# A change to a kernel

A Trainium2 kernel in Tile. Each change is traced through the code before it is run; then its result is given, and at the end why.

## The inputs

From the reference program:

~~~python
D_MODEL = 1024
BATCH = 1
SEQ = 1024
DEPTH = 2
GRID_W = 64
ROPE_BASE = 10000.0
EPS = 1e-6
Q_BLOCK = 128
N_GROUPS = 4
GROUP_W = D_MODEL // N_GROUPS
MIX_W = N_GROUPS * GROUP_W
A_HEADS = 4
A_NOPE = 64
A_ROPE = 32
A_VDIM = GROUP_W // A_HEADS
A_Q_LORA = 192
A_KV_LORA = 128
A_COLS = A_Q_LORA + A_KV_LORA + A_ROPE
B_HEADS = 4
B_KV_HEADS = 2
B_HDIM = GROUP_W // B_HEADS
B_COLS = (B_HEADS + 2 * B_KV_HEADS) * B_HDIM
C_HEADS = 4
C_HDIM = GROUP_W // C_HEADS
C_NGROUPS = 2
C_STATE = 64
C_CHUNK = 128
C_XBC = GROUP_W + 2 * C_NGROUPS * C_STATE
C_COLS = GROUP_W + C_XBC + 2 * C_HEADS
D_HEADS = 4
D_HDIM = GROUP_W // D_HEADS
D_CHUNK = 64
D_QKV = 3 * GROUP_W
D_COLS = D_QKV + GROUP_W + 4 * D_HEADS
IN_COLS = A_COLS + B_COLS + C_COLS + D_COLS
CONV_W = 3
D_FF = 2816
FFN_CONV_W = 3
kernel_name = "bidir_hybrid_parallel_heads_mla_gqa_ssd_deltanet"
_drawn_inputs = setup_inputs
def setup_inputs(seed: int = 0) -> dict:
    key = jax.random.key(seed)
    ks = iter(jax.random.split(key, 40))
    nrm = lambda shape, scale: jax.random.normal(next(ks), shape, jnp.float32) * scale
    gain = lambda shape: 1.0 + nrm(shape, 0.05)
    log_a = lambda h: jnp.log(jax.random.uniform(next(ks), (DEPTH, 2, h), jnp.float32, 1.0, 16.0))
    def dt_bias(h):
        dt = jnp.exp(jax.random.uniform(next(ks), (DEPTH, 2, h), jnp.float32, math.log(1e-3), math.log(1e-1)))
        return dt + jnp.log(-jnp.expm1(-dt))
    return {
        "x": nrm((BATCH, SEQ, D_MODEL), 1.0),
        "pre_mix_norm": gain((DEPTH, D_MODEL)),
        "w_in": nrm((DEPTH, D_MODEL, IN_COLS), D_MODEL ** -0.5),
        "a_q_norm": gain((DEPTH, A_Q_LORA)),
        "a_w_uq": nrm((DEPTH, A_Q_LORA, A_HEADS * (A_NOPE + A_ROPE)), A_Q_LORA ** -0.5),
        "a_kv_norm": gain((DEPTH, A_KV_LORA)),
        "a_w_ukv": nrm((DEPTH, A_KV_LORA, A_HEADS * (A_NOPE + A_VDIM)), A_KV_LORA ** -0.5),
        "a_out_norm": gain((DEPTH, GROUP_W)),
        "b_q_norm": gain((DEPTH, B_HDIM)),
        "b_k_norm": gain((DEPTH, B_HDIM)),
        "b_out_norm": gain((DEPTH, GROUP_W)),
        "c_conv_w": nrm((DEPTH, CONV_W, C_XBC), CONV_W ** -0.5),
        "c_conv_b": nrm((DEPTH, C_XBC), 0.02),
        "c_a_log": log_a(C_HEADS),
        "c_dt_bias": dt_bias(C_HEADS),
        "c_d_skip": 1.0 + nrm((DEPTH, C_HEADS), 0.1),
        "c_out_norm": gain((DEPTH, GROUP_W)),
        "d_conv_w": nrm((DEPTH, CONV_W, D_QKV), CONV_W ** -0.5),
        "d_a_log": log_a(D_HEADS),
        "d_dt_bias": dt_bias(D_HEADS),
        "d_out_norm": gain((DEPTH, D_HDIM)),
        "w_out": nrm((DEPTH, MIX_W, D_MODEL), MIX_W ** -0.5),
        "post_mix_norm": gain((DEPTH, D_MODEL)),
        "pre_ffn_norm": gain((DEPTH, D_MODEL)),
        "f_w_in": nrm((DEPTH, D_MODEL, 2 * D_FF), D_MODEL ** -0.5),
        "f_conv_w": nrm((DEPTH, FFN_CONV_W, 2 * D_FF), FFN_CONV_W ** -0.5),
        "f_conv_b": nrm((DEPTH, 2 * D_FF), 0.02),
        "f_w_out": nrm((DEPTH, D_FF, D_MODEL), D_FF ** -0.5),
        "post_ffn_norm": gain((DEPTH, D_MODEL)),
    }
def setup_inputs(seed=0):
    import zlib
    import numpy as np
    out = dict(_drawn_inputs(seed))
    spreads = {}
    factors = {}
    for name, (base, spread) in spreads.items():
        noise = np.random.default_rng([zlib.crc32(name.encode()), seed]).standard_normal(out[name].shape)
        drawn = base * np.exp(spread * noise) if base else spread * noise
        out[name] = __import__('jax').numpy.asarray(drawn.astype(out[name].dtype))
    for name, factor in factors.items():
        out[name] = (out[name] * factor).astype(out[name].dtype)
    return out
~~~

## The kernel

This version passes the check below. Parts that the changes do not touch are left out, as marked.

~~~python
import math
from contextlib import ExitStack, contextmanager
import numpy as np
import concourse.bass as bass
import concourse.tile as tile
from concourse import mybir
from concourse.masks import make_identity
F32 = mybir.dt.float32
F32R = mybir.dt.float32r
I32 = mybir.dt.int32
BF16 = mybir.dt.bfloat16
AF = mybir.ActivationFunctionType
ALU = mybir.AluOpType
AX = mybir.AxisListType
PSUM = bass.MemoryType.PSUM
DRAM = bass.MemoryType.DRAM
EPS = 1e-6
IN_A, IN_B, IN_ZC, IN_XBC, IN_DT, IN_QKV, IN_ZD, IN_AB = 0, 352, 864, 1120, 1632, 1640, 2408, 2664
N_MASK = 8 * 128 + 2 * 64 + 2 * 64 + 64
N_ROPE = 8 * (32 + 32 + 64 + 64)
DM = 1024
L = 1024
NT = 8
NK = 8
D_FF = 2816
NFF = D_FF // 128
class Trunk:
    def __init__(self, tc, ctx):
        self.tc = tc
        self.nc = tc.nc
        self.ctx = ctx
        self.uid = 0
    def nm(self, s):
        self.uid += 1
        return f"{s}_{self.uid}"
    def pool(self, stack, name, bufs=1, **kw):
        return stack.enter_context(self.tc.tile_pool(name=name, bufs=bufs, reuse_waits="tile", **kw)
                                   if "space" not in kw else
                                   self.tc.tile_pool(name=name, bufs=bufs, **kw))
    def t(self, pool, shape, dt, tag, **kw):
        return pool.tile(shape, dt, tag=tag, name=self.nm(tag), **kw)
# ... lines 42 to 63 left out
    def load_rope_a(self):
        a = self.s2([128, 512], nm="ropeA")
        self.nc.gpsimd.dma_start(a, self.rope_src[:, 0:512])
        self.cosA = a[:, 0:256].rearrange("p (t c) -> p t c", t=8)
        self.sinA = a[:, 256:512].rearrange("p (t c) -> p t c", t=8)
    def load_rope_b(self):
        b = self.s4([128, 1024], nm="ropeB")
        self.nc.gpsimd.dma_start(b, self.rope_src[:, 512:1536])
        self.cosB = b[:, 0:512].rearrange("p (t c) -> p t c", t=8)
        self.sinB = b[:, 512:1024].rearrange("p (t c) -> p t c", t=8)
    def s4(self, shape, dt=F32, nm="s4"):
        return self.mem.tile(shape, dt, tag="s4", name=self.nm(nm), bufs=self.n4)
    def s2(self, shape, dt=F32, nm="s2"):
        return self.mem.tile(shape, dt, tag="s2", name=self.nm(nm), bufs=self.n2)
    def s1(self, shape, dt=F32, nm="s1"):
        return self.mem.tile(shape, dt, tag="s1", name=self.nm(nm), bufs=self.n1)
    @contextmanager
    def psum(self, **bufs):
        with self.tc.tile_pool(name=self.nm("ps"), bufs=1, space=PSUM, reuse_waits="tile") as pool:
            old = getattr(self, "ps", None), getattr(self, "psb", None)
            self.ps, self.psb = pool, bufs
            yield
            self.ps, self.psb = old
    def pst(self, tag, shape):
        return self.ps.tile(shape, F32, tag=tag, name=self.nm(tag), bufs=self.psb[tag])
    def p2(self, shape):
        return self.pst("p2", shape)
    def p1(self, shape):
        return self.pst("p1", shape)
    def pt(self, shape):
        return self.pst("pt", shape)
    def sc(self, shape):
        return self.pst("sc", shape)
    def split(self, hi, lo, src, eng=None):
        nc = self.nc
        nc.scalar.activation(out=hi, in_=src, func=AF.Copy)
        (eng or nc.vector).tensor_tensor(lo, src, hi.bitcast(F32), op=ALU.subtract)
# ... lines 101 to 116 left out
    def bcast_row(self, vec):
        g = self.s4([128, vec.shape[-1]], nm="gain")
        self.nc.sync.dma_start(g, vec.unsqueeze(0).to_broadcast([128, vec.shape[-1]]))
        return g
    def sumsq(self, src):
        ss = self.t(self.sml, [128, 1], F32, "ss")
        junk = self.mem.tile([128, DM], BF16, tag="s2", name=self.nm("junk"), bufs=self.n2)
        self.nc.scalar.activation(out=junk[:, :src.shape[-1]], in_=src, func=AF.Square, accum_out=ss)
        return ss
    def h_mov(self, p, k, h):
        return self.hT[p][h][k // 2][:, k % 2, :]
    def h_sta(self, p, k, i):
        return self.hT[p][i // 4][k // 2][:, k % 2, (i % 4) * 128:(i % 4 + 1) * 128]
    def prenorm(self, xt, gain):
        r = self.rstd(self.sumsq(xt), 1.0 / DM, EPS)
        hn = self.s4([128, DM], nm="hn")
        self.nc.vector.scalar_tensor_tensor(hn, xt, r, gain, op0=ALU.mult, op1=ALU.mult)
        return hn
# ... lines 135 to 167 left out
    def drain(self, gen):
        for _ in gen:
            pass
    def load_T(self, w, c0, eng=None):
        tiles = []
        for kh in range(2):
            raw = self.t(self.mem, [128, 4, 128], F32, "raw", bufs=5)
            self.nc.sync.dma_start(raw, w[kh * 512:(kh + 1) * 512, c0:c0 + 128].rearrange("(k p) c -> p k c", p=128))
            wh = self.mem.tile([128, 4, 128], F32R, tag="s2", name=self.nm("wh"), bufs=self.n2)
            wl = self.mem.tile([128, 4, 128], F32R, tag="s2", name=self.nm("wl"), bufs=self.n2)
# ... lines 178 to 190 left out
    def run_T(self, jobs, nxt, eng=None):
        prev = None
        for i, (w, c0, post) in enumerate(jobs):
            cur = nxt
            if i + 1 < len(jobs):
                nxt = self.load_T(*jobs[i + 1][:2], eng)
            pm = self.gemm_T(cur, i < 2)
            if prev:
                prev()
            prev = lambda post=post, pm=pm: post(pm)
            yield i
        prev()
        yield len(jobs)
    def ffn_first(self, l, P):
        self.ffn_w = self.load_T(P["f_w_in"][l], 0)
    def ffn(self, l, P, tail):
        nc = self.nc
        w_in, w_out = P["f_w_in"][l], P["f_w_out"][l]
        G = 2
        NG = NFF // G
# ... lines 211 to 217 left out
        def side(pm, fi):
            y = self.s4([128, L], nm="cy")
            self.conv(y, pm, *(cw[:, j, fi:fi + 1] for j in range(4)))
            return y
# ... lines 222 to 271 left out
        for i in self.run_T(jobs, self.ffn_w):
            gi, r = divmod(i, per)
            if r == 0 and gi < NG:
                for j in range(G):
                    load_out(gi * G + j)
            if r == 1 and 0 < gi < NG:
                for tk in range(NT):
                    out_tile(gi - 1, tk)
        self.drain(self.skew(NT, lambda i, _: out_tile(NG - 1, i), *tail()))
    def conv(self, y, p, w0, w1, w2, b=None):
        nc = self.nc
        n = p.shape[-1]
        if b is None:
            nc.scalar.activation(out=y, in_=p, func=AF.Copy, scale=w1)
        else:
            nc.scalar.activation(out=y, in_=p, func=AF.Identity, scale=w1, bias=b)
        nc.vector.scalar_tensor_tensor(y[:, 1:], p[:, :n - 1], w0, y[:, 1:], op0=ALU.mult, op1=ALU.add)
        nc.vector.scalar_tensor_tensor(y[:, :n - 1], p[:, 1:], w2, y[:, :n - 1], op0=ALU.mult, op1=ALU.add)
def shape_consts():
    t = np.arange(128)[:, None]
    i = np.arange(128)[None, :]
    rel = [t <= i, t >= i, t > i, t < i]
    same = (t // 64) == (i // 64)
    il = np.arange(64)[None, :]
    cols = rel + [r & same for r in rel]
    cols += [(t % 64) <= il, (t % 64) >= il]
    cols += [np.broadcast_to(t < 64, (128, 64)), np.broadcast_to(t >= 64, (128, 64)), np.ones((128, 64), bool)]
    masks = np.concatenate([np.asarray(c, np.float32) for c in cols], axis=1)
    rope = []
    for rot in (32, 64):
        row = np.repeat(np.arange(16), 64).astype(np.float32)
        col = np.tile(np.arange(64), 16).astype(np.float32)
        sec = rot // 2
        inv = np.float32(10000.0) ** (-np.arange(0, sec, 2, dtype=np.float32) / np.float32(sec))
        inv = inv.astype(np.float32)
        ar, ac = row[:, None] * inv, col[:, None] * inv
        ang = np.concatenate([ar, ar, ac, ac], axis=-1).astype(np.float32)
        sgn = np.tile(np.repeat(np.array([-1.0, 1.0], np.float32), rot // 4), 2)
        for tab in (np.cos(ang), np.sin(ang) * sgn):
            rope.append(tab.astype(np.float32).reshape(8, 128, rot).transpose(1, 0, 2).reshape(128, 8 * rot))
    return np.ascontiguousarray(masks), np.ascontiguousarray(np.concatenate(rope, axis=1))
def bc(ap, axis, n):
    ap = ap.unsqueeze(axis)
    shape = list(ap.shape)
    shape[axis] = n
    return ap.to_broadcast(shape)
class Mix(Trunk):
    def par(self, shape, tag):
        return self.mem.tile(shape, F32, tag="par_" + tag, name=self.nm(tag), bufs=1)
    def params(self, l, P):
        nc = self.nc
        ld = nc.gpsimd.dma_start
        self.cwc = self.par([128, 4, 4], "cwc")
        self.cwd = self.par([128, 3, 6], "cwd")
        for j in range(3):
            ld(self.cwc[:, j, :], P["c_conv_w"][l, j].rearrange("(f p) -> p f", p=128))
            ld(self.cwd[:, j, :], P["d_conv_w"][l, j].rearrange("(f p) -> p f", p=128))
        ld(self.cwc[:, 3, :], P["c_conv_b"][l].rearrange("(f p) -> p f", p=128))
        nc.vector.tensor_scalar(self.cwc, self.cwc, 0.5, None, op0=ALU.mult)
        nc.vector.tensor_scalar(self.cwd, self.cwd, 0.5, None, op0=ALU.mult)
        self.bias16 = self.par([128, 16], "b16")
        self.negA = self.par([128, 16], "negA")
        for t, c, d in ((self.bias16, "c_dt_bias", "d_dt_bias"), (self.negA, "c_a_log", "d_a_log")):
            for o, n in ((0, c), (8, d)):
                ld(t[:, o:o + 8], P[n][l].rearrange("d h -> (d h)").unsqueeze(0).to_broadcast([128, 8]))
        nc.scalar.activation(out=self.negA, in_=self.negA, func=AF.Exp)
        nc.vector.tensor_scalar(self.negA, self.negA, -1.0, None, op0=ALU.mult)
        self.dsk = self.par([128, 4], "dsk")
        ld(self.dsk, P["c_d_skip"][l].unsqueeze(0).to_broadcast([128, 4]))
        self.gcol = self.par([128, 3], "gcol")
        ld(self.gcol[:, 0:1], P["a_q_norm"][l, 0:128].unsqueeze(1))
        ld(self.gcol[0:64, 1:2], P["a_q_norm"][l, 128:192].unsqueeze(1))
        ld(self.gcol[:, 2:3], P["a_kv_norm"][l].unsqueeze(1))
        self.og = self.s4([128, 4, 256], nm="og")
        for i, n in enumerate(("a_out_norm", "b_out_norm", "c_out_norm")):
            ld(self.og[:, i, :], P[n][l].unsqueeze(0).to_broadcast([128, 256]))
        for h in range(4):
            ld(self.og[:, 3, h * 64:(h + 1) * 64], P["d_out_norm"][l].unsqueeze(0).to_broadcast([128, 64]))
        nc.vector.tensor_scalar(self.og[:, 3, :], self.og[:, 3, :], 0.5, None, op0=ALU.mult)
    def silu_inplace(self, y, th):
        nc = self.nc
        nc.scalar.activation(out=th, in_=y, func=AF.Tanh)
        nc.vector.scalar_tensor_tensor(y, th, 1.0, y, op0=ALU.add, op1=ALU.mult)
    def transposed(self, src, sink, n=128):
        for c in range(2):
            pt = self.pt([128, 4, 128])
            for t in range(4):
                self.nc.tensor.transpose(pt[:n, t, :], src(4 * c + t), self.ident)
            sink(c, pt[:n])
    def nat_load(self, w, pieces, eng=None):
        nc = self.nc
        n = sum(p[1] for p in pieces)
        st = 2 if n <= 256 else 1
        wt = []
        for k in range(0, NK, st):
            raw = self.t(self.mem, [128, st, 512 // st], F32, "raw", bufs=5)
            o = 0
            for c0, cn in pieces:
                nc.sync.dma_start(raw[:, :, o:o + cn], w[k * 128:(k + st) * 128, c0:c0 + cn].rearrange("(s p) c -> p s c", p=128))
                o += cn
            ww = self.s4([128, 2, st, 512 // st], F32R, "wn")
            self.split(ww[:, 0, :, :n], ww[:, 1, :, :n], raw[:, :, :n], eng)
            wt += [(ww[:, 0, s, :n], ww[:, 1, s, :n]) for s in range(st)]
        return wt
    def nat_step(self, wt, i, evac):
        n = wt[0][0].shape[-1]
        po = self.pt([128, 512])[:, :n]
        for k in range(NK):
            for a, b in ((0, 0), (0, 1), (1, 0)):
                self.nc.tensor.matmul(po, self.h_sta(a, k, i), wt[k][b], start=(k == 0 and a == 0 and b == 0), stop=(k == 7 and a == 1))
        evac(i, po)
    def begin(self, l, P):
        w = P["w_in"][l]
        dram = lambda n, s: self.dr.tile(s, F32, name=self.nm(n), tag=n)
        self.pa_d, self.pb_d, self.z_d = dram("pa_d", [L, 352]), dram("pb_d", [L, 512]), dram("z_d", [L, 512])
        self.k_d, self.v_d, self.qT_d = dram("k_d", [L, 256]), dram("v_d", [L, 256]), dram("qT_d", [2, 128, L])
        self.xs_d, self.bn_d, self.bt_d = dram("xs_d", [L, 256]), dram("bn_d", [L, 128]), dram("bt_d", [128, L])
        self.ct_d = dram("ct_d", [8, 128, 2, 128])
        self.params(l, P)
        self.gin = self.par([128, 8, 24], "gin")
        self.wA = self.nat_load(w, [(IN_A, 352), (IN_DT, 8), (IN_AB, 16)])
        self.kT, self.qT = [None, None], [None, None]
    def step_a(self, i):
        nc = self.nc
        def evac(i, po):
            e = self.s2([128, 512], nm="pa")
            nc.scalar.activation(out=e[:, :376], in_=po, func=AF.Copy)
            nc.gpsimd.tensor_copy(self.gin[:, i, :], e[:, 352:376])
            nc.sync.dma_start(self.pa_d[i * 128:(i + 1) * 128, :], e[:, :352])
        self.nat_step(self.wA, i, evac)
    def nats(self, l, P):
        nc = self.nc
        w = P["w_in"][l]
        def ev_b(i, po, o):
            e = self.s1([128, 256], nm="pb")
            nc.scalar.activation(out=e, in_=po, func=AF.Copy)
            nc.sync.dma_start(self.pb_d[i * 128:(i + 1) * 128, o:o + 256], e)
        def ev_z(i, po, o):
            th = self.s1([128, 256], nm="zth")
            nc.scalar.activation(out=th, in_=po, func=AF.Tanh, scale=0.5)
            nc.vector.scalar_tensor_tensor(th, th, 1.0, po, op0=ALU.add, op1=ALU.mult)
            nc.sync.dma_start(self.z_d[i * 128:(i + 1) * 128, o:o + 256], th)
        chunks = ((IN_B, ev_b, 0), (IN_B + 256, ev_b, 256), (IN_ZC, ev_z, 0), (IN_ZD, ev_z, 256))
        nxt = self.nat_load(w, [(chunks[0][0], 256)], nc.gpsimd)
        yield
        for j, (c0, ev, o) in enumerate(chunks):
            cur = nxt
            if j < 3:
                nxt = self.nat_load(w, [(chunks[j + 1][0], 256)], nc.gpsimd)
            for i in range(NT):
                self.nat_step(cur, i, lambda i, po: ev(i, po, o))
                yield
    def T_jobs(self, l, P):
        w = P["w_in"][l]
        jobs = []
        for typ, hp in ((1, 0), (0, 0), (1, 1), (0, 1), (2, 0), (2, 1)):
            jobs.append((w, IN_QKV + (typ * 2 + hp) * 128, lambda pm, typ=typ, hp=hp: self.d_tile(typ, hp, pm)))
        for j in (2, 3, 0, 1):
            jobs.append((w, IN_XBC + j * 128, lambda pm, j=j: self.c_tile(j, pm)))
        return jobs
    def d_tile(self, typ, hp, pm):
        nc = self.nc
        j = typ * 2 + hp
        y = self.s4([128, L], nm="dy")
        self.conv(y, pm, *(self.cwd[:, i, j:j + 1] for i in range(3)))
        th = self.s4([128, L], nm="dth")
        self.silu_inplace(y, th)
        nt = self.s4([128, 8, 128], nm="dnat")
        cols = lambda t: y[:, t * 128:(t + 1) * 128]
        dst = lambda d: d[:, hp * 128:hp * 128 + 128].rearrange("(t p) c -> p t c", p=128)
        if typ == 2:
            self.transposed(cols, lambda c, p: nc.scalar.activation(out=nt[:, 4 * c:4 * c + 4, :], in_=p, func=AF.Copy))
            nc.sync.dma_start(dst(self.v_d), nt)
            return
        def norm(c, p):
            sq = th[:, c * 512:(c + 1) * 512]
            p2 = p.rearrange("p t (h c) -> p (t h) c", h=2)
            nc.scalar.activation(out=sq.rearrange("p (a c) -> p a c", c=64), in_=p2, func=AF.Square)
            ss = self.t(self.sml, [128, 8], F32, "ss8")
            nc.vector.tensor_reduce(out=ss, in_=sq.rearrange("p (a c) -> p a c", c=64), axis=AX.X, op=ALU.add)
            r = self.rstd(ss, 1.0, 1e-6, 8)
            if typ == 0:
                nc.vector.tensor_scalar(r, r, 0.125, None, op0=ALU.mult)
            nc.vector.tensor_tensor(nt[:, 4 * c:4 * c + 4, :].rearrange("p t (h c) -> p (t h) c", h=2), p2, bc(r, 2, 64), op=ALU.mult)
        self.transposed(cols, norm)
        xT = self.s4([128, L], nm="xT")
        self.transposed(lambda t: nt[:, t, :], lambda c, p: nc.scalar.activation(
            out=xT[:, c * 512:(c + 1) * 512].rearrange("p (t c) -> p t c", t=4), in_=p, func=AF.Copy))
        if typ == 1:
            nc.sync.dma_start(dst(self.k_d), nt)
            self.kT[hp] = xT
        else:
            nc.sync.dma_start(self.qT_d[hp], xT)
            self.qT[hp] = xT
    def c_tile(self, j, pm):
        nc = self.nc
        y = self.s4([128, L], nm="cy")
        self.conv(y, pm, *(self.cwc[:, i, j:j + 1] for i in range(4)))
        th = self.s4([128, L], nm="cth")
        if j == 3:
            nc.scalar.activation(out=th, in_=y, func=AF.Tanh)
            for h in range(2):
                cs = slice(h * 512, (h + 1) * 512)
                ct = self.s4([128, 4, 2, 128], nm="CT")
                for g in range(2):
                    rows = slice(64 * g, 64 * g + 64)
                    v3 = lambda a: a[rows, cs].rearrange("p (t c) -> p t c", t=4)
                    nc.gpsimd.memset(ct[rows, :, 1 - g, :], 0.0)
                    nc.vector.scalar_tensor_tensor(ct[rows, :, g, :], v3(th), 1.0, v3(y), op0=ALU.add, op1=ALU.mult)
                nc.sync.dma_start(self.ct_d[4 * h:4 * h + 4].rearrange("t p g c -> p t g c"), ct)
            return
        self.silu_inplace(y, th)
        nt = self.s4([128, 8, 128], nm="cnat")
        self.transposed(lambda t: y[:, t * 128:(t + 1) * 128],
                        lambda c, p: nc.scalar.activation(out=nt[:, 4 * c:4 * c + 4, :], in_=p, func=AF.Copy))
        if j == 2:
            nc.sync.dma_start(self.bt_d, y)
            dst = self.bn_d
        else:
            dst = self.xs_d[:, j * 128:(j + 1) * 128]
        nc.sync.dma_start(dst.rearrange("(t p) c -> p t c", p=128), nt)
    def gates(self):
        nc = self.nc
        v = nc.vector
        x = self.s1([128, 8, 16])
        self.bt = self.par([128, 8, 8], "bt")
        src = self.gin
        v.tensor_tensor(x[:, :, 0:8], src[:, :, 0:8], bc(self.bias16[:, 0:8], 1, 8), op=ALU.add)
        v.tensor_tensor(x[:, :, 8:16], src[:, :, 16:24], bc(self.bias16[:, 8:16], 1, 8), op=ALU.add)
        nc.scalar.activation(out=self.bt, in_=src[:, :, 8:16], func=AF.Exp, scale=-1.0)
        v.tensor_scalar(self.bt, self.bt, 1.0, None, op0=ALU.add)
        v.reciprocal(self.bt, self.bt)
        m, s, q = (self.s1([128, 8, 16]) for _ in range(3))
        v.scalar_tensor_tensor(m, x, -1.0, x, op0=ALU.mult, op1=ALU.max)
        nc.scalar.activation(out=m, in_=m, func=AF.Exp, scale=-1.0)
        v.tensor_scalar(s, m, 2.0, None, op0=ALU.add)
        v.reciprocal(s, s)
        v.tensor_tensor(s, s, m, op=ALU.mult)
        v.tensor_tensor(m, s, s, op=ALU.mult)
        v.tensor_scalar(q, m, 1.0 / 17, None, op0=ALU.mult)
        for k in range(7, 0, -1):
            v.scalar_tensor_tensor(q, q, 1.0 / (2 * k + 1), m, op0=ALU.add, op1=ALU.mult)
        v.scalar_tensor_tensor(q, q, 1.0, s, op0=ALU.add, op1=ALU.mult)
        v.tensor_scalar(q, q, 2.0, None, op0=ALU.mult)
        self.dt = self.par([128, 8, 16], "dt")
        v.scalar_tensor_tensor(self.dt, x, 0.0, q, op0=ALU.max, op1=ALU.add)
        ag = self.par([128, 8, 16], "ag")
        v.tensor_tensor(ag, self.dt, bc(self.negA, 1, 8), op=ALU.mult)
        self.ag = ag
        pe = self.p1([128, 8, 8, 4])
        for kind in range(8):
            o = (kind // 4) * 8 + (kind % 2) * 4
            nc.tensor.matmul(pe[:, kind], self.mask[kind], ag[:, :, o:o + 4], start=True, stop=True)
        self.ex = self.par([128, 8, 8, 4], "ex")
        nc.scalar.activation(out=self.ex, in_=pe[:, :, :, :], func=AF.Exp)
        pg = self.p1([128, 3, 32])
        a4 = ag.rearrange("p t (k h) -> p t k h", k=4)
        for g in range(2):
            nc.tensor.matmul(pg[64 * g:64 * g + 64, 0, :], self.ones, a4[:, :, 0:2, 2 * g:2 * g + 2], start=True, stop=True)
        for hh in range(2):
            for cc in range(2):
                nc.tensor.matmul(pg[64 * hh:64 * hh + 64, 1 + cc, :], self.half[cc], a4[:, :, 2:4, hh::2], start=True, stop=True)
        ge = self.par([128, 3, 8, 2, 2], "ge")
        nc.scalar.activation(out=ge, in_=pg.rearrange("p a (t d h) -> p a t d h", t=8, d=2), func=AF.Exp)
        self.ge = ge
        gs = self.par([128, 16, 4], "gsc")
        es = self.par([128, 16, 4], "es")
        g = nc.gpsimd
        for cc in range(2):
            rows = slice(64 * cc, 64 * cc + 64)
            g.tensor_copy(es[rows, cc::2, :], self.ex[rows, 4, :, :])
            g.tensor_copy(gs[:, cc::2, 0:2], ge[:, 1 + cc, :, 0, :])
            for t in range(8):
                g.tensor_copy(es[rows, 15 - 2 * t - cc, :], self.ex[rows, 5, t, :])
                g.tensor_copy(gs[:, 15 - 2 * t - cc, 2:4], ge[:, 1 + cc, t, 1, :])
        self.gs, self.es = gs, es
    def mixer_c(self, o_d):
        nc = self.nc
        v, g = nc.vector, nc.gpsimd
        ex5 = self.ex
        Sin = [self.s4([128, 4, 2, 2, 64], nm="Sin") for _ in range(2)]
        S = lambda c, d: Sin[c // 4][:, c % 4, d]
        v.memset(S(0, 0), 0.0)
        v.memset(S(7, 1), 0.0)
        def load(c):
            xs = self.s1([128, 4, 64], nm="xs")
            nc.sync.dma_start(xs.rearrange("p h c -> p (h c)"), self.xs_d[c * 128:(c + 1) * 128, :])
            return xs
        def xc(xs, c, d):
            X = self.s1([128, 4, 64], nm="X")
            g.tensor_tensor(X, xs, bc(self.dt[:, c, 4 * d:4 * d + 4], 2, 64), op=ALU.mult)
            return X
# ... lines 564 to 571 left out
        for step in range(7):
# ... lines 573 to 575 left out
            for d, c, to in ((0, step, step + 1), (1, 7 - step, 6 - step)):
                xs, bn = cur[d]
                X = xc(xs, c, d)
# ... lines 579 to 586 left out
        def load_out(c):
            bt, cz, z = self.s1([128, 128], nm="bt"), self.s1([128, 2, 128], nm="cz"), self.s1([128, 4, 64], nm="zc")
            nc.sync.dma_start(bt, self.bt_d[:, c * 128:(c + 1) * 128])
            nc.sync.dma_start(cz, self.ct_d[c])
            nc.sync.dma_start(z.rearrange("p a b -> p (a b)"), self.z_d[c * 128:(c + 1) * 128, 0:256])
            return load(c), bt, cz, z
        nxt = load_out(0)
        for c in range(8):
# ... lines 595 to 605 left out
            for d in range(2):
                Xs.append(xc(xs, c, d))
                R = self.s2([128, 4, 128], nm="R")
# ... lines 609 to 611 left out
                E = self.s2([128, 2, 2, 128], nm="E")
# ... lines 613 to 633 left out
            v.scalar_tensor_tensor(yf, yf, r, self.og[:, 2, :], op0=ALU.mult, op1=ALU.mult)
            nc.sync.dma_start(o_d[c * 128:(c + 1) * 128, 512:768], yf)
            yield
    def d_prep(self):
        nc = self.nc
        v, g = nc.vector, nc.gpsimd
        self.ni_d = self.dr.tile([2, 8, 4, 2, 64, 64], F32, name=self.nm("ni_d"), tag="ni_d")
        self.u_d = self.dr.tile([2, 8, 4, 2, 2, 32, 32], F32, name=self.nm("u_d"), tag="u_d")
        self.x_d = self.dr.tile([2, 8, 4, 2, 32, 32], F32, name=self.nm("x_d"), tag="x_d")
        self.q_d = self.dr.tile([2, 8, 128, 256], F32, name=self.nm("q_d"), tag="q_d")
        self.kdc = self.par([128, 2, 8, 4], "kdc")
        v.tensor_tensor(self.kdc, self.ex[:, 6:8], self.bt.rearrange("p t (d h) -> p d t h", d=2), op=ALU.mult)
        for t in range(8):
            pd = self.p1([128, 2, 4, 64])
            R = self.s2([128, 2, 4, 64], nm="R")
            for d in range(2):
                g.tensor_tensor(R[:, d], bc(self.lmask[:, d], 1, 4), bc(self.ag[:, t, 8 + 4 * d:12 + 4 * d], 2, 64), op=ALU.mult)
                nc.tensor.matmul(pd[:, d], self.mask[6 + d], R[:, d], start=True, stop=True)
            E = self.s2([128, 2, 4, 64], nm="E")
            nc.scalar.activation(out=E, in_=pd, func=AF.Exp)
            for d in range(2):
                g.tensor_tensor(E[:, d], E[:, d], bc(self.lmask[:, d], 1, 4), op=ALU.mult)
                g.tensor_tensor(E[:, d], E[:, d], bc(self.bt[:, t, 4 * d:4 * d + 4], 2, 64), op=ALU.mult)
            pk = [self.p1([128, 2, 2, 64]) for _ in range(2)]
            for hp in range(2):
                for hh in range(2):
                    for cc in range(2):
                        o = t * 128 + 64 * cc
                        rows = slice(64 * hh, 64 * hh + 64)
                        for k, m in ((0, self.kT), (1, self.qT)):
                            nc.tensor.matmul(pk[hh][64 * cc:64 * cc + 64, hp, k, :], self.kT[hp][rows, o:o + 64], m[hp][rows, o:o + 64],
                                             start=True, stop=True)
            for d in range(2):
                nt, qt = self.s1([128, 4, 64], nm="Nt"), self.s1([128, 4, 64], nm="Qt")
                for k, dst in ((0, nt), (1, qt)):
                    for hh in range(2):
                        v.tensor_tensor(dst[:, hh::2, :], pk[hh][:, :, k, :], E[:, d, hh::2, :], op=ALU.mult)
                for cc in range(2):
                    nc.sync.dma_start(self.ni_d[d, t, :, cc].rearrange("h j i -> j h i"), nt[64 * cc:64 * cc + 64])
                nc.sync.dma_start(self.q_d[d, t], qt.rearrange("p a b -> p (a b)"))
            yield
    def d_inverse(self):
        nc = self.nc
        v, g = nc.vector, nc.gpsimd
        niv = self.ni_d.rearrange("d t h c (b j) (e i) -> (d t h c) b j e i", b=2, e=2)
        uv = self.u_d.rearrange("d t h c b j i -> (d t h c) b (j i)")
        xv = self.x_d.rearrange("d t h c j i -> (d t h c) (j i)")
        R, Rt = [], []
        tmp = self.s4([128, 1024], nm="itmp")
        for b in range(2):
            ni = self.s4([128, 32, 32], nm="ni")
            nc.sync.dma_start(ni, niv[:, b, :, b, :])
            nn = self.s4([128, 32, 32], nm="nn")
            nc.scalar.activation(out=nn[0:64], in_=ni[0:64], func=AF.Copy, scale=-1.0)
            nc.scalar.activation(out=nn[64:128], in_=ni[64:128].rearrange("p j i -> p i j"), func=AF.Copy, scale=-1.0)
            r = self.s4([128, 32, 32], nm="ri")
            rf = r.rearrange("p a b -> p (a b)")
            g.memset(rf, 0.0)
            g.memset(rf[:, ::33], 1.0)
            for i in range(1, 32):
                tv = tmp[:, :i * i].rearrange("p (a b) -> p a b", a=i)
                v.tensor_tensor(tv, r[:, :i, :i], bc(nn[:, :i, i], 1, i), op=ALU.mult)
                v.tensor_reduce(out=r[:, :i, i], in_=tv, axis=AX.X, op=ALU.add)
                yield
            R.append(r)
        for b in range(2):
            rt = self.s4([128, 32, 32], nm="rt")
            nc.scalar.activation(out=rt, in_=R[b].rearrange("p j i -> p i j"), func=AF.Copy)
            Rt.append(rt)
            nc.sync.dma_start(uv[0:64, b], R[b][0:64].rearrange("p j i -> p (j i)"))
            nc.sync.dma_start(uv[64:128, b], Rt[b][64:128].rearrange("p j i -> p (j i)"))
        nc.sync.dma_start(xv[0:64], Rt[0][0:64].rearrange("p j i -> p (j i)"))
        nc.sync.dma_start(xv[64:128], R[1][64:128].rearrange("p j i -> p (j i)"))
        NX, X = self.s4([128, 8, 4, 32], nm="NX"), self.s4([128, 8, 4, 32], nm="Xi")
        for d in range(2):
            for cc in range(2):
                o = cc * 64 + d * 32
                nc.sync.dma_start(NX[o:o + 32], self.ni_d[d, :, :, cc, d * 32:d * 32 + 32, (1 - d) * 32:(1 - d) * 32 + 32].rearrange("t h j i -> j (t h) i"))
                nc.sync.dma_start(X[o:o + 32], self.x_d[d, :, :, cc].rearrange("t h j i -> j t h i"))
        self.Et = [self.s1([128, 2, 4, 32], nm="Et") for _ in range(4)]
        for tp in range(4):
            pe = self.p1([128, 2, 4, 32])
            for t2 in range(2):
                t = 2 * tp + t2
                for h in range(4):
                    for d in range(2):
                        for cc in range(2):
                            ra = slice(cc * 64 + d * 32, cc * 64 + d * 32 + 32)
                            rb = slice(cc * 64 + (1 - d) * 32, cc * 64 + (1 - d) * 32 + 32)
                            nc.tensor.matmul(pe[rb, t2, h, :], NX[ra, t, h, :], X[ra, t, h, :], start=True, stop=True)
            nc.scalar.activation(out=self.Et[tp], in_=pe, func=AF.Copy)
            yield
    def d_full_inverse(self, t, d):
        nc = self.nc
        U = self.s1([128, 4, 64], nm="U")
# ... lines 729 to 744 left out
    def mixer_d(self, o_d):
# ... lines 746 to 748 left out
        def chunk_ops(t, d):
            U = self.d_full_inverse(t, d)
# ... lines 751 to 781 left out
        S = None
# ... lines 783 to 786 left out
        for s in range(16):
# ... lines 788 to 819 left out
            if s < 15:
                S = S2
            yield
            if s > 0:
                self.scan_out(Qt, Od, o_d, *outs[s - 1])
            if s < 14:
                d = s % 2
                t = s // 2 + 1
                chunk_ops(t if d == 0 else 7 - t, d)
            yield
        self.scan_out(Qt, Od, o_d, *outs[15])
        yield
    def scan_out(self, Qt, Od, o_d, s, S, vt, dc, qs):
        nc = self.nc
        v, g = nc.vector, nc.gpsimd
# ... lines 835 to 862 left out
        if s >= 8 and s % 2 == 1:
            for t in (s // 2, (15 - s) // 2):
                self.d_out(t, Od[t // 4][:, t % 4], o_d)
    def d_out(self, t, o, o_d):
        nc = self.nc
        v, g = nc.vector, nc.gpsimd
# ... lines 869 to 878 left out
        v.tensor_tensor(z, z, o, op=ALU.mult)
        nc.sync.dma_start(o_d[ck, 768:1024], z.rearrange("p a b -> p (a b)"))
    def attend(self, scale, nh, get_q, get_k, get_v, o_nat, passes, done=None):
        nc = self.nc
        v = nc.vector
        state = {}
        def scores(h, t):
# ... lines 886 to 889 left out
            K, Q = state["K"], state["Q"]
# ... lines 891 to 899 left out
        def weights(h, t, s, nm):
            p = self.s4([128, L], nm="p")
            rs = self.t(self.sml, [128, 1], F32, "rs", bufs=8)
            nc.scalar.activation(out=p, in_=s, func=AF.Exp, scale=scale, bias=nm, accum_out=rs)
            v.reciprocal(rs, rs)
            return h, t, p, rs
# ... lines 906 to 916 left out
        def product(h, t, pT, rs):
            V = get_v(h)
# ... lines 919 to 935 left out
        for i in range(nh * 8 + 3):
# ... lines 937 to 944 left out
            yield
    def group_out(self, o_nat, gi, o_d):
        nc = self.nc
        ss = self.t(self.sml, [128, 8], F32, "ss8")
# ... lines 949 to 952 left out
        for t in range(8):
            o = o_nat[t // 4][:, t % 4, :]
            nc.vector.scalar_tensor_tensor(o, o, r[:, t:t + 1], self.og[:, gi, :], op0=ALU.mult, op1=ALU.mult)
            nc.sync.dma_start(o_d[t * 128:(t + 1) * 128, gi * 256:gi * 256 + 256], o)
    def rope(self, eng, out, x, cos, sin, tmp, tmp2):
        r = x.shape[-1] // 4
# ... lines 959 to 965 left out
    def prep_b(self, l, P):
        nc = self.nc
        v, g = nc.vector, nc.gpsimd
        self.load_rope_b()
        tab = []
        for n in ("b_q_norm", "b_k_norm"):
            gr = self.t(self.mem, [128, 2, 64], F32, "gB", bufs=2)
            nc.gpsimd.dma_start(gr[:, 0, :], P[n][l].unsqueeze(0).to_broadcast([128, 64]))
            for s in range(2):
                for hf in range(2):
                    a, b = (2 * s + hf) * 16, (2 * s + 1 - hf) * 16
                    g.tensor_copy(gr[:, 1, a:a + 16], gr[:, 0, b:b + 16])
            tb = self.s4([128, 2, 8, 64], nm="tabB")
            g.tensor_tensor(tb[:, 0], self.cosB, bc(gr[:, 0, :], 1, 8), op=ALU.mult)
            g.tensor_tensor(tb[:, 1], self.sinB, bc(gr[:, 1, :], 1, 8), op=ALU.mult)
            tab.append(tb)
        V = [self.s4([128, 8, 128], F32R, "Vb") for _ in range(2)]
        kd = []
        qb_d = self.dr.tile([L, 256], F32, name=self.nm("qb_d"), tag="qb_d")
        for p in range(4):
            pb = self.s4([128, 2, 512], nm="pB")
            nc.sync.dma_start(pb, self.pb_d[p * 256:(p + 1) * 256, :].rearrange("(t p) c -> p t c", p=128))
            sq = self.s4([128, 2, 6, 64])
            nc.scalar.activation(out=sq.rearrange("p t h c -> p t (h c)"), in_=pb[:, :, :384], func=AF.Square)
            ss = self.t(self.sml, [128, 12], F32, "ss12", bufs=2)
            v.tensor_reduce(out=ss, in_=sq.rearrange("p t h c -> p (t h) c"), axis=AX.X, op=ALU.add)
            r = self.rstd(ss, 1.0 / 64, EPS, 12)
            for t2 in range(2):
                x3 = pb[:, t2, :384].rearrange("p (h c) -> p h c", h=6)
                v.tensor_tensor(x3, x3, bc(r[:, t2 * 6:t2 * 6 + 6], 2, 64), op=ALU.mult)
            kt = self.s2([128, 2, 2, 2, 64], nm="kdup")
            for tb, h0, hn in ((tab[1], 4, 2), (tab[0], 0, 4)):
                for t2 in range(2):
                    x = pb[:, t2, h0 * 64:(h0 + hn) * 64].rearrange("p (h c) -> p h c", h=hn)
                    t = 2 * p + t2
                    tmp, tmp2 = self.s1([128, hn, 64]), self.s1([128, hn, 64])
                    outs = [kt[:, t2, :, 0, :], kt[:, t2, :, 1, :]] if h0 else [x]
                    self.rope(v, outs, x, bc(tb[:, 0, t, :], 1, hn), bc(tb[:, 1, t, :], 1, hn), tmp, tmp2)
            nc.sync.dma_start(qb_d[p * 256:(p + 1) * 256, :].rearrange("(t p) c -> p t c", p=128), pb[:, :, 0:256])
            kd.append(kt)
            yield
            for j in range(2):
                self.split(V[j][:, 2 * p:2 * p + 2, 0:64], V[j][:, 2 * p:2 * p + 2, 64:128], pb[:, :, 384 + 64 * j:448 + 64 * j], g)
        kh = []
        for j in range(2):
            k = self.s4([128, 8, 128], F32R, "khl")
            def sink(c, pt):
                ks = k[:, 4 * c:4 * c + 4, :]
                nc.scalar.activation(out=ks, in_=pt, func=AF.Copy)
                v.tensor_tensor(ks[64:128], pt[64:128], ks[64:128].bitcast(F32), op=ALU.subtract)
            self.transposed(lambda t: kd[t // 2][:, t % 2, j, :, :].rearrange("p a c -> p (a c)"), sink)
            kh.append(k.rearrange("p t c -> p (t c)"))
            yield
        self.b_state = kh, V, qb_d
    def attend_b(self, tail):
        nc = self.nc
        kh, V, qb_d = self.b_state
        def get_q(h, half):
            qn = self.s2([128, 4, 2, 64], nm="qn")
            for a in range(2):
                nc.sync.dma_start(qn[:, :, a, :], qb_d[half * 512:(half + 1) * 512, h * 64:h * 64 + 64].rearrange("(t p) c -> p t c", p=128))
            pq = self.pt([128, 4, 128])
            for i in range(4):
                nc.tensor.transpose(pq[:, i, :], qn[:, i, :, :].rearrange("p a c -> p (a c)"), self.ident)
            qh, ql = self.s2([128, 512], F32R, "qh"), self.s2([128, 512], F32R, "ql")
            self.split(qh, ql, pq.rearrange("p a c -> p (a c)"))
            return qh, ql
        o_nat = [self.s4([128, 4, 256], nm="oB") for _ in range(2)]
        self.oB = {}
        def done(t):
            o = o_nat[t // 4][:, t % 4, :]
            r = self.rstd(self.sumsq(o), 1.0 / 256, EPS)
            self.oB[t] = self.s1([128, 256], nm="oBn")
            nc.vector.scalar_tensor_tensor(self.oB[t], o, r, self.og[:, 1, :], op0=ALU.mult, op1=ALU.mult)
            if t in (1, 3, 5):
                next(tail)
        yield from self.attend(0.125, 4, get_q, lambda h: (kh[h // 2],), lambda h: (lambda kt: V[h // 2][:, kt, :]), o_nat, ((0, 0), (1, 0)), done)
    def prep_a(self, l, P):
        nc = self.nc
        v, g = nc.vector, nc.gpsimd
        self.load_rope_a()
        wq = []
        for i, (r0, rn) in enumerate(((0, 128), (128, 64))):
            raw = self.t(self.mem, [128, 512], F32, "raw", bufs=5)
            nc.sync.dma_start(raw[:rn, :384], P["a_w_uq"][l, r0:r0 + rn, :])
            ww = self.s4([128, 2, 512], F32R, "wuq")
            nc.scalar.activation(out=ww[:rn, 0, :384], in_=raw[:rn, :384], func=AF.Copy, scale=self.gcol[:rn, i:i + 1])
            v.scalar_tensor_tensor(ww[:rn, 1, :384], raw[:rn, :384], self.gcol[:rn, i:i + 1], ww[:rn, 0, :384].bitcast(F32), op0=ALU.mult, op1=ALU.subtract)
            wq.append(ww[:rn])
        raw = self.t(self.mem, [128, 512], F32, "raw", bufs=5)
        nc.sync.dma_start(raw, P["a_w_ukv"][l])
        wkv = self.s4([128, 2, 512], F32R, "wukv")
        nc.scalar.activation(out=wkv[:, 0, :], in_=raw, func=AF.Copy, scale=self.gcol[:, 2:3])
        v.scalar_tensor_tensor(wkv[:, 1, :], raw, self.gcol[:, 2:3], wkv[:, 0, :].bitcast(F32), op0=ALU.mult, op1=ALU.subtract)
        ssq, ssk = self.t(self.sml, [128, 8], F32, "ss8"), self.t(self.sml, [128, 8], F32, "ss8")
        for t in range(8):
            junk = self.s1([128, 256])
            src = self.s2([128, 352], nm="pa1")
            nc.sync.dma_start(src, self.pa_d[t * 128:(t + 1) * 128, :])
            nc.scalar.activation(out=junk[:, :192], in_=src[:, 0:192], func=AF.Square, accum_out=ssq[:, t:t + 1])
            junk = self.s1([128, 256])
            nc.scalar.activation(out=junk[:, :128], in_=src[:, 192:320], func=AF.Square, accum_out=ssk[:, t:t + 1])
        rq = self.rstd(ssq, 1.0 / 192, EPS, 8)
        rk = self.rstd(ssk, 1.0 / 128, EPS, 8)
        VA = []
        qa_d = self.dr.tile([L, 4, 96], F32, name=self.nm("qa_d"), tag="qa_d")
        ka_d = self.dr.tile([L, 4, 96], F32, name=self.nm("ka_d"), tag="ka_d")
        for t in range(8):
            src = self.s2([128, 352], nm="pa2")
            nc.sync.dma_start(src, self.pa_d[t * 128:(t + 1) * 128, :])
            if t % 2 == 0:
                VA.append(self.s4([128, 2, 4, 128], F32R, "VA"))
            pl = self.pt([128, 3, 128])
            nc.tensor.transpose(pl[:, 0, :], src[:, 0:128], self.ident)
            nc.tensor.transpose(pl[:, 1, :], src[:, 192:320], self.ident)
            nc.tensor.transpose(pl[:64, 2, :], src[:, 128:192], self.ident)
            lh, ll = self.s2([128, 3, 128], F32R, "lh"), self.s2([128, 3, 128], F32R, "ll")
            self.split(lh[:, 0:2, :], ll[:, 0:2, :], pl[:, 0:2, :])
            self.split(lh[:64, 2, :], ll[:64, 2, :], pl[:64, 2, :])
            pq = self.pt([128, 384])
            for i, (a, b) in enumerate(((0, 0), (0, 1), (1, 0))):
                st = (lh, ll)[a]
                nc.tensor.matmul(pq, st[:, 0, :], wq[0][:, b, :384], start=(i == 0), stop=False)
                nc.tensor.matmul(pq, st[:64, 2, :], wq[1][:, b, :384], start=False, stop=(i == 2))
            pk = self.pt([128, 4, 128])
            for i, (a, b) in enumerate(((0, 0), (0, 1), (1, 0))):
                nc.tensor.matmul(pk, (lh, ll)[a][:, 1, :], wkv[:, b, :], start=(i == 0), stop=(i == 2))
            q = self.s2([128, 4, 96], nm="qa")
            nc.scalar.activation(out=q.rearrange("p h c -> p (h c)"), in_=pq, func=AF.Copy, scale=rq[:, t:t + 1])
            k = self.s2([128, 4, 96], nm="ka")
            nc.scalar.activation(out=k[:, :, 0:64], in_=pk[:, :, 0:64], func=AF.Copy, scale=rk[:, t:t + 1])
            V = VA[-1][:, t % 2]
            nc.scalar.activation(out=V[:, :, 0:64], in_=pk[:, :, 64:128], func=AF.Copy, scale=rk[:, t:t + 1])
            v.scalar_tensor_tensor(V[:, :, 64:128], pk[:, :, 64:128], rk[:, t:t + 1], V[:, :, 0:64].bitcast(F32), op0=ALU.mult, op1=ALU.subtract)
            tmp, tmp2 = self.s1([128, 4, 32]), self.s1([128, 4, 32])
            cos, sin = self.cosA[:, t, :], self.sinA[:, t, :]
            self.rope(v, [q[:, :, 64:96]], q[:, :, 64:96], bc(cos, 1, 4), bc(sin, 1, 4), tmp, tmp2)
            tmp = self.s1([128, 32])
            tmp2 = self.s1([128, 32])
            self.rope(g, [tmp], src[:, 320:352], cos, sin, tmp, tmp2)
            g.tensor_copy(k[:, :, 64:96], bc(tmp, 1, 4))
            nc.sync.dma_start(qa_d[t * 128:(t + 1) * 128], q)
            nc.sync.dma_start(ka_d[t * 128:(t + 1) * 128], k)
            yield
        self.a_state = VA, qa_d, ka_d
    def attend_a(self, o_d):
        nc = self.nc
        VA, qa_d, ka_d = self.a_state
        def get_q(h, half):
            qn = self.s2([128, 4, 96], nm="qn")
            nc.sync.dma_start(qn, qa_d[half * 512:(half + 1) * 512, h, :].rearrange("(t p) c -> p t c", p=128))
            pq = self.pt([128, 4, 128])
            for i in range(4):
                nc.tensor.transpose(pq[:96, i, :], qn[:, i, :], self.ident)
            qh, ql = self.s2([128, 512], F32R, "qh"), self.s2([128, 512], F32R, "ql")
            self.split(qh[:96], ql[:96], pq[:96].rearrange("p a c -> p (a c)"))
            return qh[:96], ql[:96]
        def get_k(h):
            kn = self.s4([128, 8, 96], nm="kn")
            nc.sync.dma_start(kn, ka_d[:, h, :].rearrange("(t p) c -> p t c", p=128))
            kh, kl = self.s4([128, 8, 128], F32R, "kh"), self.s4([128, 8, 128], F32R, "kl")
            self.transposed(lambda t: kn[:, t, :], lambda c, pt: self.split(kh[:96, 4 * c:4 * c + 4, :], kl[:96, 4 * c:4 * c + 4, :], pt),
                            n=96)
            return kh[:96].rearrange("p t c -> p (t c)"), kl[:96].rearrange("p t c -> p (t c)")
        o_nat = [self.s4([128, 4, 256], nm="oA") for _ in range(2)]
        yield from self.attend(96 ** -0.5, 4, get_q, get_k, lambda h: (lambda kt: VA[kt // 2][:, kt % 2, h, :]), o_nat, ((0, 0), (0, 1), (1, 0)))
        self.group_out(o_nat, 0, o_d)
    def weave(self, *streams):
        items = []
        for i, (gen, n, t0, t1) in enumerate(streams):
            items.append([t0, i, gen, (t1 - t0) / n, True])
        while items:
            it = min(items, key=lambda x: (x[0], x[1]))
            try:
                next(it[2])
                it[0] += it[3]
            except StopIteration:
                items.remove(it)
    def chain(self, *gens):
        for g in gens:
            yield from g
    def mix(self, l, P, o_d, tail):
        first = self.load_T(*self.T_jobs(l, P)[0][:2])
        self.gates()
        self.weave((self.run_T(self.T_jobs(l, P), first, self.nc.gpsimd), 11, 0, 11),
                   (self.nats(l, P), 33, 9.5, 19),
                   (self.d_prep(), 8, 4.5, 9.5),
                   (self.d_inverse(), 66, 9.6, 18),
                   (self.mixer_c(o_d), 15, 11, 19))
        att = self.chain(self.prep_a(l, P), self.attend_a(o_d), self.attend_b(tail))
        self.weave((self.mixer_d(o_d), 35, 0, 60), (att, 8 + 35 + 35, 0, 78), (self.prep_b(l, P), 6, 12, 40))
    def out_proj(self, l, P, o_d, *tail):
        nc = self.nc
        W = []
        for k in range(NK):
            ws = [self.s4([128, DM], F32R, "wo") for _ in range(2)]
            for c in range(2):
                cs = slice(c * 512, (c + 1) * 512)
                raw = self.t(self.mem, [128, 512], F32, "raw", bufs=5)
                nc.sync.dma_start(raw, P["w_out"][l, k * 128:(k + 1) * 128, cs])
                self.split(ws[0][:, cs], ws[1][:, cs], raw)
            W.append(ws)
        def load(i, _):
            op = {1: self.oB.pop(i)}
            for c in (0, 2, 3):
                op[c] = self.s1([128, 256], nm="orow")
                nc.sync.dma_start(op[c], o_d[i * 128:(i + 1) * 128, c * 256:(c + 1) * 256])
            oh, ol = [], []
            for c in range(2):
                pt = self.pt([128, 4, 128])
                for k in range(4):
                    nc.tensor.transpose(pt[:, k, :], op[c * 2 + k // 2][:, (k % 2) * 128:(k % 2) * 128 + 128], self.ident)
                for k in range(2):
                    a, b = self.s1([128, 2, 128], F32R, "oh"), self.s1([128, 2, 128], F32R, "ol")
                    self.split(a, b, pt[:, 2 * k:2 * k + 2, :])
                    oh.append(a)
                    ol.append(b)
            return oh, ol
        def product(i, st):
            oh, ol = st
            y = self.p2([128, DM])
            for c in range(2):
                cs = slice(c * 512, (c + 1) * 512)
                for k in range(NK):
                    for s, w in ((oh, 0), (oh, 1), (ol, 0)):
                        nc.tensor.matmul(y[:, cs], s[k // 2][:, k % 2, :], W[k][w][:, cs],
                                         start=(k == 0 and s is oh and w == 0), stop=(k == 7 and s is ol))
            return y
        yield from self.skew(NT, load, product, *tail)
    def run(self, P, out, layers=2):
        nc = self.nc
        tiled = lambda ap: ap.rearrange("(i p) d -> i p d", p=128)
        x_in = tiled(P["x"][0])
        gain = self.bcast_row(P["pre_mix_norm"][0])
        def first(i, _):
            xt = self.s4([128, DM], nm="x")
            nc.sync.dma_start(xt, x_in[i])
            return self.prenorm(xt, gain)
        with self.psum(p2=2, pt=2, p1=2):
            self.begin(0, P)
            self.drain(self.skew(NT, first, lambda i, hn: self.hT_tile(i, hn), lambda i, _: self.step_a(i)))
            for l in range(layers):
                self.layer(l, P, x_in, out, l == layers - 1)
                x_in = self.x_out
    def layer(self, l, P, x_in, out, last):
        tiled = lambda ap: ap.rearrange("(i p) d -> i p d", p=128)
        o_d = self.dr.tile([L, DM], F32, name=self.nm("o_d"), tag="o_d")
        x_mid = tiled(self.dr.tile([L, DM], F32, name=self.nm("x_mid"), tag="x_mid"))
        self.x_out = x_out = tiled(out[0]) if last else tiled(self.dr.tile([L, DM], F32, name=self.nm("x_nxt"), tag="x_nxt"))
        gains, held = [], []
        def flip(i, hn):
            if i < 4:
                self.hT_tile(i, hn)
            else:
                held.append((i, hn))
        def start(i, y):
            if i == 0:
                gains.extend(self.bcast_row(P[n][l]) for n in ("post_mix_norm", "pre_ffn_norm"))
            return self.postnorm(i, y, x_in, gains[0], x_mid, True)
        tail = self.out_proj(l, P, o_d, start, lambda i, xr: self.prenorm(xr, gains[1]), flip)
        self.mix(l, P, o_d, tail)
        self.drain(tail)
        self.ffn_first(l, P)
        for i, hn in held:
            self.hT_tile(i, hn)
        def end():
            gp = self.bcast_row(P["post_ffn_norm"][l])
            st = [lambda i, y: self.postnorm(i, y, x_mid, gp, x_out)]
            if not last:
                gn = self.bcast_row(P["pre_mix_norm"][l + 1])
                self.begin(l + 1, P)
                st += [lambda i, xr: self.prenorm(xr, gn), lambda i, hn: self.hT_tile(i, hn), lambda i, _: self.step_a(i)]
            return st
        self.ffn(l, P, end)
def trunk_kernel(tc, out, masks, rope, **params):
    with ExitStack() as ctx:
        m = Mix(tc, ctx)
        m.setup()
        m.load_consts(masks, rope)
        m.run(params, out)
_NAMES = ["x", "pre_mix_norm", "w_in", "a_q_norm", "a_w_uq", "a_kv_norm", "a_w_ukv", "a_out_norm",
          "b_q_norm", "b_k_norm", "b_out_norm", "c_conv_w", "c_conv_b", "c_a_log", "c_dt_bias", "c_d_skip",
          "c_out_norm", "d_conv_w", "d_a_log", "d_dt_bias", "d_out_norm", "w_out", "post_mix_norm",
          "pre_ffn_norm", "f_w_in", "f_conv_w", "f_conv_b", "f_w_out", "post_ffn_norm"]
def kernel(**inputs):
    import concourse.bacc as _bacc
    from concourse.bass_utils import run_bass_kernel_spmd as _run
    nc = _bacc.Bacc("TRN2", target_bir_lowering=False, num_devices=1)
    masks, rope = shape_consts()
    arrays, aps = {}, {}
    for name in _NAMES + ["masks", "rope"]:
        a = np.ascontiguousarray({"masks": masks, "rope": rope}[name] if name in ("masks", "rope") else inputs[name])
        arrays[f"in_{name}_dram"] = a
        aps[name] = nc.dram_tensor(f"in_{name}_dram", a.shape, mybir.dt.from_np(a.dtype), kind="ExternalInput").ap()
    out = nc.dram_tensor("out_0_dram", (1, L, DM), F32, kind="ExternalOutput").ap()
    with tile.TileContext(nc) as tc:
        trunk_kernel(tc, out, **aps)
    r = _run(nc, [arrays], core_ids=[0])
    return r.results[0]["out_0_dram"]
~~~

## The check

Each version is built for the chip and then run in the instruction-level simulator with its race detector on. The run must end, and the outputs must be finite and agree with the reference within bounds. A version can fail by a data race, a semaphore race, a deadlock, NaN or inf, wrong values, a read of memory that it has not written, or a refusal by the build. The simulator fills memory that was never written with NaN and refuses most reads of bytes that still belong to an earlier tile. Tile gives a tile its slot at its first write; tiles of one tag take their slots in the order in which the code first writes them, while other ready work may be reordered; a deadlock over slots is found when the kernel is built.

## Change 1, to the kernel above

~~~diff
--- before.py
+++ after.py
@@ -1150,10 +1150,9 @@
         self.weave((self.run_T(self.T_jobs(l, P), first, self.nc.gpsimd), 11, 0, 11),
                    (self.nats(l, P), 33, 9.5, 19),
                    (self.d_prep(), 8, 4.5, 9.5),
-                   (self.d_inverse(), 66, 9.6, 18),
-                   (self.mixer_c(o_d), 15, 11, 19))
-        att = self.chain(self.prep_a(l, P), self.attend_a(o_d), self.attend_b(tail))
-        self.weave((self.mixer_d(o_d), 35, 0, 60), (att, 8 + 35 + 35, 0, 78), (self.prep_b(l, P), 6, 12, 40))
+                   (self.mixer_c(o_d), 15, 10.5, 19))
+        att = self.chain(self.attend_a(o_d), self.attend_b(tail))
+        self.weave((self.prep_a(l, P), 8, 0, 14), (self.d_inverse(), 66, 0, 14), (self.mixer_d(o_d), 35, 15, 70), (att, 35 + 35, 15, 88), (self.prep_b(l, P), 6, 25, 45))
     def out_proj(self, l, P, o_d, *tail):
         nc = self.nc
         W = []
~~~

### Trace

1. The diff, in order.
 - The entry `(self.d_inverse(), 66, 9.6, 18)` leaves the first weave.
 - `mixer_c` goes from window 11..19 to 10.5..19, still 15 steps. It reads `xs_d`, `bn_d`, `bt_d`, `ct_d`, `z_d`.
 - `prep_a` leaves the chain `att`. It becomes its own stream, 8 steps in 0..14, with tags s1, s2, s4, raw, pt.
 - `d_inverse` joins the second weave, 66 steps in 0..14: s4, `u_d`, `x_d`, `ni_d`, `Et`, PSUM tag p1.
 - `mixer_d` moves to 15..70, `att` to 15..88 with 70 steps, `prep_b` to 25..45.

2. Is `d_inverse` output complete before `mixer_d` reads it? It yields 2*31 + 4 = 66 times. Its 66th resume, at 14 - 14/66 = 13.79, writes `self.Et[3]`. `mixer_d` begins at 15. aside, `d_inverse` takes `ni_d`, and `mixer_d` the `kT`-derived `q_d`, from `d_prep`, in the first weave; the gates come from `self.gates()`, called before that weave. Nothing printed in the first weave reads `Et` or `u_d`. Closed.

3. Is `self.a_state` set before `attend_a` unpacks it? `prep_a` takes 1.75 per step, so its eighth resume is at 12.25. The ninth, at 14, runs past the last yield and sets `self.a_state`. `att` first resumes at 15, and a generator body does not run earlier. Closed by `self.a_state = VA, qa_d, ka_d`.

4. Does `prep_b` finish before `attend_b`? `att` steps by 73/70 = 1.043. With the 35 steps of `attend_a`, `attend_b` begins near 51.5, and `prep_b` ends at 45. `mixer_d` ends at 70. The last head of `attend_b` starts 24 steps in, near 76.5, so `next(tail)` with its `o_d` reads comes later. Closed.

5. Slots of s4 while `prep_a` and `d_inverse` overlap: `og` 1, `wuq` 2, `wukv` 1, `VA` up to 4, and `tmp`, `ni`, `nn`, two `r`, which makes about 13. In the old first weave the same five stood beside eight `wn`, two `Sin` and `og`, 16. `n4` is set in left-out lines, so the exact limit is not shown, but this part does not grow.

6. Does `mixer_c` at 10.5 still follow the producers of `xs_d`, `bn_d`, `bt_d`, `ct_d`? `run_T` steps by 1 over ten jobs. Job 9's post runs in resume 10, at t = 10, through the final `prev()`. 10 < 10.5, so all four are traced first.

7. `z_d` is produced by `nats`, stepping 9.5/33 = 0.28788 from 9.5. Resume 0 loads weights; resumes 1..8 and 9..16 are the two B chunks. Chunk `(IN_ZC, ev_z, 0)` takes resumes 17..24. Row tile 0 is written at 9.5 + 17*0.28788 = 14.394, tile 1 at 14.682, tile 2 at 14.970, tile 7 at 16.409.

8. The consumer `mixer_c` has 15 steps, seven from `for step in range(7)` and eight from the loop with the printed closing `yield`. Resume 7 therefore executes `nxt = load_out(0)` and iteration c = 0.
 Before the change: 11 + 7*(8/15) = 14.733. After: 10.5 + 7*(8.5/15) = 14.467.
 `load_out(0)` at 14.467 follows tile 0 at 14.394, by 0.07.

9. Does iteration 0 also fetch row 1? The assignment `nxt = load_out(0)` stands before the loop, and the printed `yield` ends the body. A next-chunk prefetch must be in the left-out part of the body, hence within the same resume. Its exact line is unseen, but the name and placement of `nxt` leave little else.
 Old time 14.733 was just after tile 1 at 14.682. New time 14.467 precedes it by 0.215. So `self.z_d[128:256, 0:256]` is read before its write is traced.
 Next trip: c = 1 at 15.033 reads tile 2, written 14.970; in order. c = 6 at 17.867 reads tile 7, written 16.409; in order. Only tile 1 is early.

10. What does that read get? Tile's dependencies follow traced order, so the later write waits for the read, not the reverse. No race results. In layer 0 those rows of `z_d` have had no write, so the DMA into `z` takes bytes never written, NaN in the simulator.

11. Weighing: steps 2 to 6 show no printed fault. The early fetch of `z_d` tile 1 is the same on every schedule, given the prefetch. The forecast is a read of unwritten memory, with NaN in the output as its alternative description. The remaining doubt is the unseen loop line.

Verdict before the run: it reads memory that it has not written, or goes out of bounds (chance of passing: 13 in 100).

### Result

The version produced NaN or inf.

~~~text
NonfiniteError: z_d_8_83 has 32768 nan elements, 100%
~~~

## Trying a fix

Steps 8 to 10 found this fault. The message names `z_d_8_83`; its 32768 elements are 128 rows times 256 columns, one row tile read by `load_out(1)`, all unwritten. The edited `mixer_c` window is the trigger, so its own start must return to 11.

~~~diff
--- before.py
+++ after.py
@@ -1151,5 +1151,5 @@
                    (self.nats(l, P), 33, 9.5, 19),
                    (self.d_prep(), 8, 4.5, 9.5),
-                   (self.mixer_c(o_d), 15, 10.5, 19))
+                   (self.mixer_c(o_d), 15, 11, 19))
         att = self.chain(self.attend_a(o_d), self.attend_b(tail))
         self.weave((self.prep_a(l, P), 8, 0, 14), (self.d_inverse(), 66, 0, 14), (self.mixer_d(o_d), 35, 15, 70), (att, 35 + 35, 15, 88), (self.prep_b(l, P), 6, 25, 45))
~~~

Resume 7 of `mixer_c` returns to 14.733, after z tile 1 at 14.682; later prefetches gain more margin, since 8/15 exceeds 0.288. The moved `d_inverse`, the separate `prep_a` and all second-weave windows remain. The NaN may have hidden an order fault in that second weave, whose unprinted `mixer_d` leaves doubt. Its printed producers still precede their readers, and the early s4 count is about 13, so passing is likely. Chance of passing: 86 in 100.

The patched version passed the check.

The pass, not run on a chip, confirms that the order is cured with both moved streams kept; it gives up the earlier `mixer_c` start and leaves a margin of 0.051. "read by `load_out(1)`" is a guess at a left-out line, likely true. "must return to 11" is false: a window of 10.5 to 20 would put resume 7 at 14.933, after 14.682, though no run tried it.

## Why change 1 failed

The rule comes from the code: `weave` resumes the generator with the smallest time, so where one stream reads from DRAM what another stores, the resume that traces the read must come later in that order than the one that traces the write. Before the change, resume 7 at 14.733 followed the store of tile 1 by 0.051; only that margin protected it.

A chip would be harmed (not run): the program itself reads those rows before it writes them, so the mixer takes whatever DRAM held.

The trace in hindsight. The forecast was right about the failure and its cause; the check reported it as NaN, which step 11 gave as the alternative description, and not under the verdict's own heading. Steps 7 to 9 decided it, and step 10 named the NaN.

Step 8 took the seven yields of the `step` loop from the count of 15, and step 9 took the prefetch from the name `nxt`; both rest on left-out lines. The message and the pass of the patched version support them, though neither gives the row. Step 5 left the s4 limit open, and its count of five for `d_inverse` leaves out the two `rt`, `NX` and `X`, which it also takes from s4 near its end; the patched version, which keeps the moved streams, settles that they build and run. The orders of steps 2 to 4 hold there too, and that of step 6 gains half a unit.

To carry over. When a stream's start time moves in a hand-timed interleaving, compute the time of each DRAM read, prefetches included, against the time of the store that fills it; here a margin of 0.051 hid in the passing schedule.
